# Dump of the selection scores and search state to DRAM from the attention phase's sync queue

A Trainium2 kernel in raw Bass, reviewed for correctness before it was run.

## The reference

~~~python
import jax, jax.numpy as jnp
from jax import lax
import numpy as np
D_MODEL = 1024
BATCH = 1
SEQ = 1024
DEPTH = 2
DEC_BATCH = 1
DEC_SEQ = 32
PAST_LEN = 512
CHUNK = 64
N_MIXERS = 2
N_ATT = (DEPTH + N_MIXERS - 1) // N_MIXERS
N_REC = DEPTH // N_MIXERS
EPS = 1e-6
N_HEADS = 8
ATT_WIDTH = D_MODEL
HEAD_DIM = ATT_WIDTH // N_HEADS
N_KV_HEADS = 2
GROUP = N_HEADS // N_KV_HEADS
KV_WIDTH = N_KV_HEADS * HEAD_DIM
IDX_HEADS = 8
IDX_DIM = 128
MAX_SELECT = 256
QBLK = 128
ROPE_THETA = 10000.0
ATT_SCALE = HEAD_DIM ** -0.5
IDX_SCALE = (IDX_HEADS * IDX_DIM) ** -0.5
ATT_IN = 2 * ATT_WIDTH + 2 * KV_WIDTH + IDX_HEADS * IDX_DIM + IDX_DIM + IDX_HEADS
REC_HEADS = 8
REC_DK = 128
REC_DV = D_MODEL // REC_HEADS
REC_KW = REC_HEADS * REC_DK
REC_WIDTH = REC_HEADS * REC_DV
REC_IN = 2 * REC_KW + 2 * REC_WIDTH
kernel_name = 'dsa_hgrn2_streaming_step'
def split_cols(p, sizes):
    out = []
    off = 0
    for s in sizes:
        out.append(p[..., off:off + s])
        off += s
    return out
def rmsnorm(x, w):
    xf = x.astype(jnp.float32)
    y = xf * lax.rsqrt(jnp.mean(xf * xf, axis=-1, keepdims=True) + EPS)
    return (y * w.astype(jnp.float32)).astype(x.dtype)
def rope(x, pos):
    half = x.shape[-1] // 2
    inv = ROPE_THETA ** (-jnp.arange(half, dtype=jnp.float32) / half)
    ang = pos.astype(jnp.float32)[:, None] * inv[None, :]
    cos = jnp.cos(ang)[None, :, None, :]
    sin = jnp.sin(ang)[None, :, None, :]
    xf = x.astype(jnp.float32)
    x1, x2 = xf[..., :half], xf[..., half:]
    return jnp.concatenate([x1 * cos - x2 * sin, x2 * cos + x1 * sin], axis=-1).astype(x.dtype)
def attn_project(hn, w_in, pos):
    B, L, _ = hn.shape
    p = hn @ w_in
    q, k, v, z, qi, ki, wi = split_cols(p, [ATT_WIDTH, KV_WIDTH, KV_WIDTH, ATT_WIDTH, IDX_HEADS * IDX_DIM, IDX_DIM, IDX_HEADS])
    q = rope(q.reshape(B, L, N_HEADS, HEAD_DIM), pos)
    k = rope(k.reshape(B, L, N_KV_HEADS, HEAD_DIM), pos)
    v = v.reshape(B, L, N_KV_HEADS, HEAD_DIM)
    qi = rope(qi.reshape(B, L, IDX_HEADS, IDX_DIM), pos)
    ki = rope(ki.reshape(B, L, 1, IDX_DIM), pos)[:, :, 0]
    return q, k, v, z, qi, ki, wi
def dsa_attend(q, qi, wi, q_pos, k, v, ki, k_pos, n_sel):
    B, T = q.shape[:2]
    f32 = jnp.float32
    idx_logits = jnp.einsum('bthd,bsd->bths', qi.astype(f32), ki.astype(f32))
    score = jnp.einsum('bth,bths->bts', wi.astype(f32) * IDX_SCALE, jax.nn.relu(idx_logits))
    q_chunk = q_pos // CHUNK
    admissible = (k_pos[None, :] // CHUNK) <= q_chunk[:, None]
    score = jnp.where(admissible[None], score, -jnp.inf)
    _, sel = lax.top_k(score, n_sel)
    valid = (k_pos[sel] // CHUNK) <= q_chunk[None, :, None]
    take = jax.vmap(lambda rows, ids: rows[ids])
    k_sel = take(k, sel)
    v_sel = take(v, sel)
    qg = q.reshape(B, T, N_KV_HEADS, GROUP, HEAD_DIM)
    logits = jnp.einsum('btkgd,btskd->btkgs', qg, k_sel).astype(f32) * ATT_SCALE
    logits = jnp.where(valid[:, :, None, None, :], logits, -jnp.inf)
    probs = jax.nn.softmax(logits, axis=-1).astype(v.dtype)
    o = jnp.einsum('btkgs,btskd->btkgd', probs, v_sel)
    return o.reshape(B, T, N_HEADS, HEAD_DIM)
def attn_out(o, z, w_out):
    B, L = o.shape[:2]
    return (o.reshape(B, L, ATT_WIDTH) * jax.nn.silu(z)) @ w_out
def attn_prompt(hn, w_in, w_out):
    B, L, _ = hn.shape
    pos = jnp.arange(L, dtype=jnp.int32)
    q, k, v, z, qi, ki, wi = attn_project(hn, w_in, pos)
    n_sel = min(MAX_SELECT, L // 4)
    def block(b):
        start = b * QBLK
        sl = lambda a: lax.dynamic_slice_in_dim(a, start, QBLK, axis=1)
        qpos = start + jnp.arange(QBLK, dtype=jnp.int32)
        return dsa_attend(sl(q), sl(qi), sl(wi), qpos, k, v, ki, pos, n_sel)
    o = lax.map(block, jnp.arange(L // QBLK, dtype=jnp.int32))
    o = jnp.moveaxis(o, 0, 1).reshape(B, L, N_HEADS, HEAD_DIM)
    return attn_out(o, z, w_out), k, v, ki
def attn_sample(hn, w_in, w_out, ck, cv, cki):
    B, T, _ = hn.shape
    past = ck.shape[1]
    pos = past + jnp.arange(T, dtype=jnp.int32)
    q, k, v, z, qi, ki, wi = attn_project(hn, w_in, pos)
    k_all = jnp.concatenate([ck.astype(k.dtype), k], axis=1)
    v_all = jnp.concatenate([cv.astype(v.dtype), v], axis=1)
    ki_all = jnp.concatenate([cki.astype(ki.dtype), ki], axis=1)
    k_pos = jnp.arange(past + T, dtype=jnp.int32)
    n_sel = min(MAX_SELECT, (past + T) // 4)
    o = dsa_attend(q, qi, wi, pos, k_all, v_all, ki_all, k_pos, n_sel)
    return attn_out(o, z, w_out), k, v, ki
def rec_project(hn, w_in, lb):
    B, L, _ = hn.shape
    p = hn @ w_in
    q, fp, vi, z = split_cols(p, [REC_KW, REC_KW, REC_WIDTH, REC_WIDTH])
    f = lb + (1.0 - lb) * jax.nn.sigmoid(fp.astype(jnp.float32))
    q = jax.nn.silu(q.astype(jnp.float32)).reshape(B, L, REC_HEADS, REC_DK)
    g = jnp.log(f).reshape(B, L, REC_HEADS, REC_DK)
    k = (1.0 - f).reshape(B, L, REC_HEADS, REC_DK)
    v = vi.astype(jnp.float32).reshape(B, L, REC_HEADS, REC_DV)
    return q, k, v, g, z
def rec_chunk(S0, q, k, v, g):
    C = q.shape[1]
    b = jnp.cumsum(g, axis=1)
    causal = jnp.tril(jnp.ones((C, C), dtype=bool))
    diff = jnp.minimum(b[:, :, None] - b[:, None, :], 0.0)
    decay = jnp.where(causal[None, :, :, None, None], jnp.exp(diff), 0.0)
    scores = jnp.einsum('bthk,bshk,btshk->bhts', q, k, decay)
    o = jnp.einsum('bhts,bshv->bthv', scores, v) + jnp.einsum('bthk,bhkv->bthv', q * jnp.exp(b), S0)
    b_last = b[:, -1]
    S = jnp.exp(b_last)[..., None] * S0 + jnp.einsum('bshk,bshv->bhkv', k * jnp.exp(b_last[:, None] - b), v)
    return o, S
def rec_out(o, z, gnorm, w_out, dtype):
    B, L = o.shape[:2]
    o = o * lax.rsqrt(jnp.mean(o * o, axis=-1, keepdims=True) + EPS) * gnorm.astype(jnp.float32)
    o = o.reshape(B, L, REC_WIDTH) * jax.nn.silu(z.astype(jnp.float32))
    return o.astype(dtype) @ w_out
def rec_prompt(hn, w_in, w_out, gnorm, lb):
    B, L, _ = hn.shape
    q, k, v, g, z = rec_project(hn, w_in, lb)
    S0 = jnp.zeros((B, REC_HEADS, REC_DK, REC_DV), jnp.float32)
    n = L // CHUNK
    to_chunks = lambda a: jnp.moveaxis(a.reshape((B, n, CHUNK) + a.shape[2:]), 1, 0)
    def step(S, xs):
        o, S = rec_chunk(S, *xs)
        return S, o
    S, o = lax.scan(step, S0, (to_chunks(q), to_chunks(k), to_chunks(v), to_chunks(g)))
    o = jnp.moveaxis(o, 0, 1).reshape(B, L, REC_HEADS, REC_DV)
    return rec_out(o, z, gnorm, w_out, hn.dtype), S.astype(hn.dtype)
def rec_sample(hn, w_in, w_out, gnorm, lb, S0):
    q, k, v, g, z = rec_project(hn, w_in, lb)
    o, S = rec_chunk(S0.astype(jnp.float32), q, k, v, g)
    return rec_out(o, z, gnorm, w_out, hn.dtype), S.astype(S0.dtype)
def setup_inputs(seed: int = 0) -> dict:
    key = jax.random.key(seed)
    ks = jax.random.split(key, 14)
    nrm = lambda kk, shape, scale: jax.random.normal(kk, shape, jnp.float32) * scale
    return {
        'x_prompt': nrm(ks[0], (BATCH, SEQ, D_MODEL), 1.0),
        'x_sample': nrm(ks[1], (DEC_BATCH, DEC_SEQ, D_MODEL), 1.0),
        'cache_k': nrm(ks[2], (N_ATT, DEC_BATCH, PAST_LEN, N_KV_HEADS, HEAD_DIM), 1.0),
        'cache_v': nrm(ks[3], (N_ATT, DEC_BATCH, PAST_LEN, N_KV_HEADS, HEAD_DIM), 1.0),
        'cache_kidx': nrm(ks[4], (N_ATT, DEC_BATCH, PAST_LEN, IDX_DIM), 1.0),
        'state_rec': nrm(ks[5], (N_REC, DEC_BATCH, REC_HEADS, REC_DK, REC_DV), 0.3),
        'norm_w': 1.0 + nrm(ks[6], (DEPTH, D_MODEL), 0.02),
        'final_norm_w': 1.0 + nrm(ks[7], (D_MODEL,), 0.02),
        'att_w_in': nrm(ks[8], (N_ATT, D_MODEL, ATT_IN), D_MODEL ** -0.5),
        'att_w_out': nrm(ks[9], (N_ATT, ATT_WIDTH, D_MODEL), ATT_WIDTH ** -0.5),
        'rec_w_in': nrm(ks[10], (N_REC, D_MODEL, REC_IN), D_MODEL ** -0.5),
        'rec_w_out': nrm(ks[11], (N_REC, REC_WIDTH, D_MODEL), REC_WIDTH ** -0.5),
        'rec_gnorm_w': 1.0 + nrm(ks[12], (N_REC, REC_HEADS, REC_DV), 0.02),
        'rec_lb_logits': nrm(ks[13], (N_REC, REC_KW), 0.5),
    }
def reference(x_prompt, x_sample, cache_k, cache_v, cache_kidx, state_rec, norm_w, final_norm_w,
              att_w_in, att_w_out, rec_w_in, rec_w_out, rec_gnorm_w, rec_lb_logits):
    p_lb = jax.nn.softmax(rec_lb_logits.astype(jnp.float32), axis=0)
    lb = jnp.cumsum(p_lb, axis=0) - p_lb[0]
    h = x_prompt
    kp, vp, kip, sp = [], [], [], []
    for i in range(DEPTH):
        j = i // N_MIXERS
        hn = rmsnorm(h, norm_w[i])
        if i % N_MIXERS == 0:
            out, k, v, ki = attn_prompt(hn, att_w_in[j], att_w_out[j])
            kp.append(k)
            vp.append(v)
            kip.append(ki)
        else:
            out, s = rec_prompt(hn, rec_w_in[j], rec_w_out[j], rec_gnorm_w[j], lb[j])
            sp.append(s)
        h = h + out
    y_prompt = rmsnorm(h, final_norm_w)
    h = x_sample
    ks_, vs_, kis_, ss_ = [], [], [], []
    for i in range(DEPTH):
        j = i // N_MIXERS
        hn = rmsnorm(h, norm_w[i])
        if i % N_MIXERS == 0:
            out, k, v, ki = attn_sample(hn, att_w_in[j], att_w_out[j], cache_k[j], cache_v[j], cache_kidx[j])
            ks_.append(k)
            vs_.append(v)
            kis_.append(ki)
        else:
            out, s = rec_sample(hn, rec_w_in[j], rec_w_out[j], rec_gnorm_w[j], lb[j], state_rec[j])
            ss_.append(s)
        h = h + out
    y_sample = rmsnorm(h, final_norm_w)
    k_prompt = jnp.stack(kp)
    v_prompt = jnp.stack(vp)
    kidx_prompt = jnp.stack(kip)
    state_rec_prompt = jnp.stack(sp)
    k_sample = jnp.stack(ks_)
    v_sample = jnp.stack(vs_)
    kidx_sample = jnp.stack(kis_)
    state_rec_sample = jnp.stack(ss_)
    return (y_prompt, y_sample, k_prompt, v_prompt, kidx_prompt, state_rec_prompt,
            k_sample, v_sample, kidx_sample, state_rec_sample)
_drawn_inputs = setup_inputs
def setup_inputs(seed=0):
    import zlib
    import numpy as np
    out = dict(_drawn_inputs(seed))
    spreads = {}
    factors = {'state_rec': 7.621, 'final_norm_w': 2.863, 'rec_gnorm_w': 5.538}
    for name, (base, spread) in spreads.items():
        noise = np.random.default_rng([zlib.crc32(name.encode()), seed]).standard_normal(out[name].shape)
        drawn = base * np.exp(spread * noise) if base else spread * noise
        out[name] = __import__('jax').numpy.asarray(drawn.astype(out[name].dtype))
    for name, factor in factors.items():
        out[name] = (out[name] * factor).astype(out[name].dtype)
    return out
~~~

## The kernel before

This version passed the check below.

Parts that the change does not touch are left out, as marked.

~~~python
from contextlib import ExitStack
import numpy as np
import concourse.bass as bass
from concourse import mybir
ALU = mybir.AluOpType
ACT = mybir.ActivationFunctionType
AX = mybir.AxisListType
F32 = mybir.dt.float32
F32R = mybir.dt.float32r
BF16 = mybir.dt.bfloat16
U32 = mybir.dt.uint32
U8 = mybir.dt.uint8
P = 128
D = 1024
KT = D // P
SEQ, DEC, PAST = 1024, 32, 512
T = SEQ + DEC
NT = (T + P - 1) // P
SAMPLE = NT - 1
CW = T // 3
EPS = 1e-6
HEADS, KVH, GROUP, HD = 8, 2, 4, 128
IH = 8
ATT_SCALE = HD ** -0.5
IDX_SCALE = (IH * 128) ** -0.5
SEL_PROMPT, SEL_SAMPLE = 256, (PAST + DEC) // 4
BLK = 64
KEYS_S = PAST + DEC
FAR = -3.0e38
OFF = 1.0e30
Q0, K0, V0, Z0, QI0, KI0, WI0 = 0, 1024, 1280, 1536, 2560, 3584, 3712
VW = KVH * HD + IH
W_SLOTS = 3
TILES = [KI0] + [QI0 + P * i for i in range(IH)] + [K0 + P * i for i in range(KVH)]
for _i in range(HEADS):
    TILES += [Q0 + P * _i, Z0 + P * _i]
RH, DK, DV = 8, 128, 128
REC_Q, REC_F, REC_V, REC_Z = range(4)
REC_TILES = [(_part, _head) for _head in range(RH) for _part in (REC_F, REC_Q, REC_V, REC_Z)]
REC_SLOTS = 3
LEVELS = 6
G_FLOOR = 1.0e-19
def rows(t):
    return DEC if t == SAMPLE else P
def span(t):
    return slice(t * P, t * P + rows(t))
def keys(t):
    return KEYS_S if t == SAMPLE else P * (t + 1)
class Space:
    def __init__(self, nc, start):
        self.nc, self.at = nc, start
    def __call__(self, name, shape, dt=F32):
        t = self.nc.alloc_sbuf_tensor_at(name, shape, dt, offset=self.at)
        size = (2 if dt == BF16 else 4) * int(np.prod(shape[1:]))
        self.at += (size + 31) // 32 * 32
        return t
BIG = KT * T * 4
def build(nc, io):
    with ExitStack() as ctx:
        def sem(name):
            return ctx.enter_context(nc.semaphore(name))
        ps = [ctx.enter_context(nc.psum_tensor(f"bank{i}", [P, 512], F32)) for i in range(4)]
        wide = ctx.enter_context(nc.psum_tensor("wide", [P, 4, 512], F32))
        space = Space(nc, (nc.sbuf_base + 31) // 32 * 32)
        ident = space("ident", [P, P])
        columns = space("columns", [P, 4, KT])
        half = space("minus_half", [P, 1])
        stats = space("stats", [P, 3, NT])
        hi_at, lo_at, third_at = (space.at + i * BIG for i in range(3))
        rest_at = space.at + 3 * BIG
        S = dict(io=io, sem=sem, ps=ps, wide=wide, ident=ident, columns=columns, half=half, stats=stats,
                 lo_at=lo_at, third_at=third_at, rest_at=rest_at)
        S["hn_hi"] = Space(nc, hi_at)("hn_hi", [P, KT, T], F32R)
        S["hn_lo"] = Space(nc, lo_at)("hn_lo", [P, KT, T], F32R)
        S["gT"] = Space(nc, third_at)("qiT_zT_gT", [P, KT, T])
        S["pT"] = Space(nc, hi_at)("pT", [P, 2, 8, GROUP, P])
        S["wf_raw"] = Space(nc, hi_at)("wf_raw", [P, KT, D])
        S["wf_lo"] = Space(nc, hi_at)("wf_lo", [P, KT, D], F32R)
        S["wf_hi"] = Space(nc, lo_at)("wf_hi", [P, KT, D], F32R)
        S["rw_raw"] = Space(nc, third_at)("rw_raw", [P, REC_SLOTS, KT, P])
        S["rw_lo"] = Space(nc, third_at)("rw_lo", [P, REC_SLOTS, KT, P], F32R)
        S["rw_hi"] = Space(nc, third_at + REC_SLOTS * KT * P * 4)("rw_hi", [P, REC_SLOTS, KT, P], F32R)
        S["rec_raw_in"] = [sem(f"rec_raw_in{i}") for i in range(REC_SLOTS)]
        S["rec_hi_done"], S["rec_lo_done"] = sem("rw_hi"), sem("rw_lo")
        S["q_dram"] = nc.dram_tensor("q_rotated", (HEADS, HD, T), F32, kind="Internal").ap()
        S["h_dram"] = nc.dram_tensor("residual", (T, D), F32, kind="Internal").ap()
        S["g_dram"] = nc.dram_tensor("gated", (RH, DV, T), F32, kind="Internal").ap()
        space = Space(nc, rest_at)
        S["kT"] = space("kT", [P, KVH, T])
        S["kiT"] = space("kiT", [P, T])
        S["v"] = space("v", [P, NT, KVH * HD])
        S["kTs"] = space("kT_sample", [P, KVH, KEYS_S])
        S["cv"] = space("cache_v", [P, PAST // P, KVH * HD])
        S["score_at"] = space.at
        S["score"] = space("score", [P, sum(keys(t) for t in range(2, NT))])
        S["open"] = space("open_mask", [P, 3 * P])
        v_at = space.at - (3 * P + sum(keys(t) for t in range(2, NT)) - PAST // P * 384) * 4
        S["wv_raw"] = Space(nc, v_at)("wv_raw", [P, KT, VW])
        S["wv_lo"] = Space(nc, v_at)("wv_lo", [P, KT, VW], F32R)
        w_at = space.at
        S["w_raw"] = space("w_raw", [P, W_SLOTS, KT, P])
        S["w_lo"] = Space(nc, w_at)("w_lo", [P, W_SLOTS, KT, P], F32R)
        S["w_hi"] = space("w_hi", [P, W_SLOTS, KT, P], F32R)
        S["q_first"] = Space(nc, space.at)("q_first", [P, 2, HEADS, P])
        S["cos"] = space("cos", [P, T])
        S["sin"] = space("sin", [P, T])
        S["wo_at"] = w_at
        S["wo_raw"] = Space(nc, w_at)("wo_raw", [P, KT, D])
        S["wo_lo"] = Space(nc, w_at)("wo_lo", [P, KT, D], F32R)
        assert w_at + KT * D * 4 <= space.at
        ni = NT - 2
        S["counts"] = space("counts", [P, 2 * ni])
        S["limits"] = space("limits", [P, 3, ni])
        S["sel"] = space("select_state", [P, 5, ni])
        S["bits"] = space("bits", [P, 3, ni], U32)
        S["marks_at"] = space.at
        S["marks"] = space("marks", [P, 2, D], BF16)
        S["ranks"] = space("ranks", [P, D])
        S["wo_hi0_at"] = space.at
        parts = Space(nc, S["marks_at"])
        S["kiT_lo"], S["kiTs_hi"] = parts("kiT_lo", [P, T], F32R), parts("kiTs_hi", [P, KEYS_S], F32R)
        assert parts.at <= space.at
        S["wo_hi"] = [Space(nc, at)(f"wo_hi{n}", [P, KT, 512], F32R) for n, at in enumerate((space.at, rest_at))]
        S["wo_hi_done"], S["wo_lo_done"] = sem("wo_hi"), sem("wo_lo")
        S["raw_in"] = [sem(f"raw_in{i}") for i in range(W_SLOTS)]
        S["w_hi_done"], S["w_lo_done"] = sem("w_hi"), sem("w_lo")
        S["tables_in"], S["cache_in"] = sem("tables_in"), sem("cache_in")
        layers(nc, S, space)
def split_normed(dve, S, layer, bank, g, t, tr_ready, count, hi_done, lo_done, act_hi_done=None):
    r = rows(t)
    dve.wait_ge(tr_ready, count)
    x = bank.rearrange("p (k q) -> p k q", k=4)[:, :, 0:r]
    w = S["columns"][:, layer, 4 * g:4 * g + 4]
    hi = S["hn_hi"][:, 4 * g:4 * g + 4, span(t)]
    if act_hi_done:
        dve.wait_ge(act_hi_done, t + 1)
    else:
        own = count if layer else t + 1
        dve.tensor_tensor(hi, x, w.unsqueeze(2).to_broadcast([P, 4, r]), ALU.mult).then_inc(hi_done, 1)
        dve.wait_ge(hi_done, own)
    for k in range(4):
        last = dve.scalar_tensor_tensor(S["hn_lo"][:, 4 * g + k, span(t)], x[:, k], w[:, k:k + 1],
                                        hi[:, k].bitcast(F32), ALU.mult, ALU.subtract)
    last.then_inc(lo_done, 1)
def product(pe, out, left, right):
    passes = [(l, r) for k in range(KT) for l, r in ((left[0](k), right[0](k)), (left[0](k), right[1](k)),
                                                     (left[1](k), right[0](k)))]
    for n, (l, r) in enumerate(passes):
        last = pe.matmul(out, l, r, start=n == 0, stop=n == len(passes) - 1)
    return last
def out_weights_hi(act, S, c):
    (ks, cols), n = weight_pieces()[c], c // 2
    act.copy(S["wo_hi"][n][:, ks, :], S["wo_raw"][:, ks, cols]).then_inc(S["wo_hi_done"], 1)
def out_weights_lo(engine, S, c):
    (ks, cols), n = weight_pieces()[c], c // 2
    engine.wait_ge(S["wo_hi_done"], c + 1)
    engine.tensor_tensor(S["wo_lo"][:, ks, cols], S["wo_raw"][:, ks, cols], S["wo_hi"][n][:, ks, :].bitcast(F32),
                         ALU.subtract).then_inc(S["wo_lo_done"], 1)
def split_weights_hi(act, S, c):
    slot = c % W_SLOTS
    act.wait_ge(S["raw_in"][slot], 16 * (c // W_SLOTS + 1))
    act.copy(S["w_hi"][:, slot], S["w_raw"][:, slot]).then_inc(S["w_hi_done"], 1)
def split_weights_lo(pool, S, c):
    slot = c % W_SLOTS
    pool.wait_ge(S["w_hi_done"], c + 1)
    pool.tensor_tensor(S["w_lo"][:, slot], S["w_raw"][:, slot], S["w_hi"][:, slot].bitcast(F32),
                       ALU.subtract).then_inc(S["w_lo_done"], 1)
def token_block(t):
    return (slice(T - P, T), slice(P - DEC, P)) if t == SAMPLE else (span(t), slice(0, P))
def weight_pieces():
    return [(slice(4 * g, 4 * g + 4), slice(512 * n, 512 * (n + 1))) for n in range(2) for g in range(2)]
def output_product(pe, S, g_parts, w_parts, t, n, chunks):
    kinds = ((0, 0), (0, 1)) if t == SAMPLE else ((0, 0), (0, 1), (1, 0))
    for k in chunks:
        for x, y in kinds:
            last = pe.matmul(out_bank(S, t, n), g_parts[x][:, t % 2, k, :], w_parts[y][n][:, k, :],
                             start=k == 0 and (x, y) == kinds[0], stop=k == KT - 1 and (x, y) == kinds[-1])
    return last
def out_bank(S, t, n):
    return S["wide"][:, 2 + t, :] if t < 2 and n == 0 else S["ps"][(2 * t + n) % 4][:]
def norm_stats_pool(pool, stats, half, t, squares_ready, count, pool_order, rstd_ready):
    r = rows(t)
    pool.wait_ge(squares_ready, count)
    pool.tensor_scalar(stats[0:r, 1, t:t + 1], stats[0:r, 0, t:t + 1], 1.0 / D, EPS, ALU.mult,
                       ALU.add).then_inc(pool_order, 1)
    pool.wait_ge(pool_order, t + 1)
    pool.tensor_tensor(stats[0:r, 2, t:t + 1], stats[0:r, 1, t:t + 1], half[0:r, :],
                       ALU.pow).then_inc(rstd_ready, 1)
def token_rows(io, t):
    if t == SAMPLE:
        return io["x_sample"][0]
    return io["x_prompt"][0, span(t), :]
def cached_keys(score):
    return score[:, 0:PAST // P * 384].rearrange("p (b c) -> p b c", b=PAST // P)
def layers(nc, S, space):
    swapped = space("swapped", [P, 3, CW])
# ... lines 197 to 226 left out
def input_norm(nc, S):
# ... lines 228 to 236 left out
    FIRST_WEIGHT = 3
# ... lines 238 to 245 left out
    KV = KVH * HD
    def sync(sp):
# ... lines 248 to 266 left out
        for name in ("cos", "sin", "limits"):
            sp.dma_start(S[name][:], io[name]).then_inc(S["tables_in"], 16)
        ck = cached_keys(S["score"])
        sp.dma_start(ck[:, :, 0:256], io["cache_k"][0, 0].rearrange("(b p) h d -> p b (h d)", p=P)).then_inc(S["cache_in"], 16)
        sp.dma_start(ck[:, :, 256:384], io["cache_kidx"][0, 0].rearrange("(b p) d -> p b d", p=P)).then_inc(S["cache_in"], 16)
# ... lines 272 to 383 left out
def attention_project(nc, S):
    io, sem, ps, wide, hn = S["io"], S["sem"], S["ps"], S["wide"], (S["hn_hi"], S["hn_lo"])
    zT, kT, kiT, v, ident, q_dram = S["gT"], S["kT"], S["kiT"], S["v"], S["ident"], S["q_dram"]
    kTs, cv, score, opened = S["kTs"], S["cv"], S["score"], S["open"]
    w_in = io["att_w_in"][0].rearrange("(k p) c -> p k c", p=P)
    qiT = zT[:, 0:2]
# ... lines 390 to 395 left out
    for t in itiles:
        at[t] = off
        off += keys(t)
    score_groups = [[(0, 2), (0, 3), (0, 4), (1, 4)], [(0, 5), (1, 5), (0, 6), (1, 6)],
                    [(0, 7), (1, 7), (0, SAMPLE), (1, SAMPLE)]]
    units, split_after = [], {}
    for c, col in enumerate(tiles):
        for part in range(3):
# ... lines 404 to 407 left out
            else:
# ... lines 409 to 412 left out
                if 2 <= c <= IH + 1:
                    units += [("score", c - 2, piece, t) for piece, t in score_groups[part]]
    N = len(units)
    dves = [u[0] == "rope" for u in units]
    n_act = list(range(N + 1))
    n_dve = [sum(dves[:i]) for i in range(N + 1)]
    n_rope = [sum(u[0] in ("rope", "q") for u in units[:i]) for i in range(N + 1)]
    n_q = [sum(u[0] == "q" for u in units[:i]) for i in range(N + 1)]
    n_score = [sum(u[0] == "score" for u in units[:i]) for i in range(N + 1)]
    last_of_tile = {u[1]: i for i, u in enumerate(units) if u[0] != "score"}
    after = {}
    for c in range(SLOTS, len(tiles)):
        projected = [i for i, u in enumerate(units) if u[0] != "score" and u[1] == c - SLOTS + 1]
        after.setdefault(projected[1], []).append(c)
    after_pool = {i + (units[i + 1][0] == "score"): cs for i, cs in after.items()}
    BITS, PACE = 31, 5000
    rope_last = max(i for i, u in enumerate(units) if u[0] == "rope")
# ... lines 430 to 446 left out
    KIS_AFTER = 5
# ... lines 448 to 458 left out
    k_tr, k_out, stored, open_done = sem("k_tr"), sem("k_out"), [sem("stored0"), sem("stored1")], sem("open_done")
    v_stored = sem("v_stored")
    raw, w_hi, w_lo = S["w_raw"], S["w_hi"], S["w_lo"]
    w = (w_hi, w_lo)
    counts, limits, sel, bits, marks, ranks = (S[n] for n in ("counts", "limits", "sel", "bits", "marks", "ranks"))
    cos, sin = S["cos"], S["sin"]
    swapped, relu, wi, kiTs = S["swapped"], S["relu"], S["wi"], S["kiTs"]
    NI = len(itiles)
    SIGNED = (itiles.index(6), itiles.index(7))
    signs = S["signs"]
    k_rows = ranks[:, 0:768].rearrange("p (s c) -> p s c", s=2)
    ck = cached_keys(score)
    if True:
        def sync(sp):
# ... lines 473 to 492 left out
            for c in range(SLOTS, len(tiles) + SLOTS):
# ... lines 494 to 497 left out
                if c == SLOTS:
                    sp.wait_ge(v_read, NT)
                    sp.dma_start(io["v_prompt"][0, 0].rearrange("(t p) h d -> p t (h d)", p=P), v[:, 0:SAMPLE, :]).then_inc(v_stored, 16)
                    sp.dma_start(io["v_sample"][0, 0].rearrange("t h d -> t (h d)"), v[0:DEC, SAMPLE, :]).then_inc(v_stored, 16)
                for i in range(done, last_of_tile[c - SLOTS] + 1):
                    if i in rows_before:
# ... lines 504 to 507 left out
        def rows_stored(engine):
            engine.wait_ge(stored[0], 32 * ((NT + 1) // 2))
            engine.wait_ge(stored[1], 32 * (NT // 2))
        S["rows_stored"], S["v_stored"], S["open_done"], S["cache_out"] = rows_stored, v_stored, open_done, cache_out
        S["units_read"], S["ropes_read"], S["k_rows_out"] = (act_read, n_act[N]), (dve_read, n_dve[N]), k_out
        def tensor(pe):
# ... lines 514 to 531 left out
            for i, (kind, c, part, target) in enumerate(units):
# ... lines 533 to 541 left out
                bank = ps[i % 4]
                if kind != "score" and c > seen:
                    seen = c
                    pe.wait_ge(lo_done, seen + 1)
# ... lines 546 to 548 left out
                else:
                    t, n = target, keys(target)
                    size = n if n <= 512 else n // 2
                    if units[i - 1][0] != "score":
                        pe.wait_ge(idx_lo_done, 1 + 3 * (c + 1) + (2 if (part, t) == score_groups[0][0] else 3))
                    of_keys = [x[:, part * size:(part + 1) * size] for x in (kis if t == SAMPLE else ki)]
# ... lines 555 to 559 left out
        def scalar(act):
# ... lines 561 to 570 left out
            def count_signs(step):
                act.wait_ge(proposed, step + 1)
                for i in SIGNED:
                    t = itiles[i]
                    act.activation(signs[0:rows(t), 0:keys(t)], score[0:rows(t), at[t]:at[t] + keys(t)], ACT.Sign,
                                   bias=bits[0:rows(t), (step + 1) % 2, i:i + 1].bitcast(F32), scale=-1.0,
                                   accum_out=counts[0:rows(t), i:i + 1]).then_inc(act_counted, 1)
                    act.wait_ge(act_counted, len(SIGNED) * step + SIGNED.index(i) + 1)
            counted = 0
            for i, (kind, c, part, target) in enumerate(units):
# ... lines 581 to 599 left out
                else:
                    s, r, n = n_score[i], rows(target), keys(target)
                    size = n if n <= 512 else n // 2
                    if s >= 2:
# ... lines 604 to 660 left out
        def vector(dve):
# ... lines 662 to 669 left out
            def tile(i, t):
                return score[0:rows(t), at[t]:at[t] + keys(t)]
            def close(t):
                if t != SAMPLE:
                    step(dve.memset(score[0:BLK, at[t] + keys(t) - BLK:at[t] + keys(t)], FAR))
            def flat(j):
                return sel[:, j, :]
            def begin():
                link(dve.memset(counts[:, NI:2 * NI], 0.0))
                link(dve.memset(counts[:, 0:NI], 2.0 * KEYS_S * P))
                step(dve.memset(sel[:], 0.0))
                link(dve.memset(bits[:], 0))
                for t in itiles:
                    close(t)
# ... lines 684 to 687 left out
            def turn():
# ... lines 689 to 692 left out
                for i, t in enumerate(itiles):
                    step(dve.tensor_scalar(sel[:, 3, i:i + 1], flat(2)[:, i:i + 1], -2.0 if i in SIGNED else -1.0,
                                           keys(t) + 1.0, ALU.mult, ALU.add))
                for i, t in enumerate(itiles):
                    r = rows(t)
                    step(dve.tensor_scalar(tile(i, t), tile(i, t), sel[0:r, 1, i:i + 1], None, ALU.mult))
                dve.wait_ge(order, n_order)
                for t in itiles:
                    close(t)
                dve.wait_ge(order, n_order)
            def count(i, t, bound, op, first):
                r = rows(t)
                dve.wait_ge(order, n_order - (i > 0))
                step(dve.tensor_scalar(marks[0:r, i % 2, 0:keys(t)], tile(i, t), bound, 0.0, op, ALU.add,
                                       accum_out=counts[0:r, first + i:first + i + 1]))
            def search(n):
                old, new = bits[:, n % 2, :], bits[:, (n + 1) % 2, :]
                def propose():
                    dve.tensor_scalar(new, old, 1 << (BITS - 1 - n), None, ALU.bitwise_or).then_inc(proposed, 1)
                    dve.wait_ge(proposed, n + 1)
                def decide():
                    dve.wait_ge(order, n_order)
                    dve.wait_ge(act_counted, len(SIGNED) * (n + 1))
                    link(dve.tensor_tensor(bits[:, 2, :], counts[:, 0:NI], flat(3), ALU.is_ge))
                    link(dve.copy_predicated(new, bits[:, 2, :], old))
                propose()
                for i, t in enumerate(itiles):
                    if i not in SIGNED:
                        count(i, t, bits[0:rows(t), (n + 1) % 2, i:i + 1].bitcast(F32), ALU.is_lt, 0)
                decide()
            def next_float():
                found, up = bits[:, BITS % 2, :], bits[:, (BITS + 1) % 2, :]
                link(dve.tensor_scalar(up, found, 0x7F800000, None, ALU.bitwise_and))
                link(dve.tensor_scalar(up.bitcast(F32), up.bitcast(F32), 2.0 ** -23, None, ALU.mult))
                link(dve.tensor_tensor(up.bitcast(F32), found.bitcast(F32), up.bitcast(F32), ALU.add))
                link(dve.memset(counts[:, 0:NI], 0.0))
                for i in SIGNED:
                    t = itiles[i]
                    count(i, t, bits[0:rows(t), (BITS + 1) % 2, i:i + 1].bitcast(F32), ALU.is_ge, 0)
                dve.wait_ge(order, n_order)
                link(dve.tensor_tensor(bits[:, 2, :], counts[:, 0:NI], flat(2), ALU.is_ge))
                for i in range(NI):
                    if i not in SIGNED:
                        step(dve.memset(bits[:, 2, i:i + 1], 0))
                dve.wait_ge(order, n_order)
                link(dve.copy_predicated(found, bits[:, 2, :], up))
            dve.wait_ge(const_in, 48)
            work = [begin, turn]
            begun = False
            for i, (kind, c, part, target) in enumerate(units):
                if kind == "rope":
                    dve.wait_ge(act_read, n_act[i + 1])
                    dst = rotated(i)
                    dve.tensor_tensor(dst, ps[i % 4][:, 0:CW], cos[:, part * CW:(part + 1) * CW],
                                      ALU.mult).then_inc(dve_read, 1)
                elif kind == "score":
                    s, r, n, h = n_score[i], rows(target), keys(target), c
                    size = n if n <= 512 else n // 2
                    dst = score[0:r, at[target] + part * size:at[target] + (part + 1) * size]
                    if s == 0:
                        dve.wait_ge(v_read, NT)
                        dve.wait_ge(cache_tr, 3)
                    dve.wait_ge(act_read, n_act[i + 1])
                    if h == 0:
                        dve.tensor_scalar(dst, relu[0:r, s % 2, 0:size], wi[0:r, target, h:h + 1], None,
                                          ALU.mult).then_inc(scored, 1)
                    else:
                        dve.wait_ge(scored, s)
                        dve.scalar_tensor_tensor(dst, relu[0:r, s % 2, 0:size], wi[0:r, target, h:h + 1], dst,
                                                 ALU.mult, ALU.add).then_inc(scored, 1)
                if i in split_after:
                    rope = split_after[i]
                    hi, lo = halves(rope)
                    dve.wait_ge(idx_hi_done, split_count(rope))
                    dve.tensor_tensor(lo, rotated(rope), hi.bitcast(F32), ALU.subtract).then_inc(idx_lo_done, 1)
                if i == KIS_AFTER:
                    dve.wait_ge(idx_hi_done, kis_count)
                    dve.tensor_tensor(kis[1][:], kiTs[:], kis[0][:].bitcast(F32), ALU.subtract).then_inc(idx_lo_done, 1)
                if kind != "score" and n_score[i] == n_score[N]:
                    if not begun:
                        begun = True
                        dve.wait_ge(scored, n_score[i])
                    if kind == "rope" and work:
                        work.pop(0)()
            for n in range(BITS):
                search(n)
            next_float()
    return dict(sync=sync, tensor=tensor, scalar=scalar, gpsimd=gpsimd, vector=vector)
def attention(nc, S):
    sem, ps, wide, pT, q_dram = S["sem"], S["ps"], S["wide"], S["pT"], S["q_dram"]
    gT, kT, v, ident = S["gT"], S["kT"], S["v"], S["ident"]
    kTs, cv, score, opened = S["kTs"], S["cv"], S["score"], S["open"]
    items = [(t, h) for t in range(NT) for h in range(HEADS)]
    N, LAG, RING = len(items), 4, 5
    masks, off = {0: opened[:, 0:P], 1: opened[:, P:3 * P]}, 0
    for t in range(2, NT):
        masks[t] = score[0:rows(t), off:off + keys(t)]
        off += keys(t)
    def banks(i):
        n = (keys(items[i][0]) + P - 1) // P
        return [(a, min(4, n - a)) for a in range(0, n, 4)]
    first_bank = [sum(len(banks(j)) for j in range(i)) for i in range(N + 1)]
    def key_rows(t, j):
        return DEC if t == SAMPLE and j == PAST // P else P
    keys_done = sem("sample_keys_done")
    logits_ready, logits_read, exp_done = sem("logits_ready"), sem("logits_read"), sem("exp_done")
    probs_ready, pT_ready, pT_out = sem("probs_ready"), sem("pT_ready"), sem("pT_out")
    mixed, gated, order, inv_done = sem("mixed"), sem("gated"), sem("mark_order"), sem("inv_done")
    counts, limits, sel, bits, marks, ranks = (S[n] for n in ("counts", "limits", "sel", "bits", "marks", "ranks"))
    logits = wide[:].rearrange("p (s b) c -> p s (b c)", s=2)
    q_in, wo_in = [sem("q_in0"), sem("q_in1")], sem("wo_in")
    w_out = S["io"]["att_w_out"][0].rearrange("(k p) c -> p k c", p=P)
    space = Space(nc, S["lo_at"])
    probs = space("probs", [P, RING, SEQ])
    low = space("low", [P, 3, N])
    q_next = space("q_tile", [P, 2, HEADS, P])
    S["marks_read"] = (logits_read, N - HEADS + 1)
    q_in_first = [sem("q_in_first0"), sem("q_in_first1")]
    def queries(t):
        return (S["q_first"] if t < 2 else q_next)[:, t % 2]
    def wait_queries(engine, t):
        if t < 2:
            engine.wait_ge(q_in_first[t], 16)
        else:
            engine.wait_ge(q_in[t % 2], 16 * (t // 2))
    if True:
        def sync(sp):
            for t in range(NT):
                if t == 2:
                    sp.wait_ge(logits_ready, 1)
                elif t >= 4:
                    sp.wait_ge(logits_ready, HEADS * (t - 1))
                sp.dma_start(queries(t)[:, :, 0:rows(t)],
                             q_dram[:, :, span(t)].rearrange("h p t -> p h t")).then_inc(
                                 q_in_first[t] if t < 2 else q_in[t % 2], 16)
                if t == 3:
                    sp.wait_ge(logits_ready, 2 * HEADS)
                    for ks, cols in weight_pieces():
                        sp.dma_start(S["wo_raw"][:, ks, cols], w_out[:, ks, cols]).then_inc(wo_in, 16)
            S["rows_stored"](sp)
            sp.wait_ge(S["v_stored"], 32)
            sp.wait_ge(wo_in, 64)
        def gpsimd(pool):
            def divide(i):
                t, h = items[i]
                r, n = rows(t), keys(t)
                pool.wait_ge(inv_done, i + 1)
                pool.tensor_scalar(probs[0:r, i % RING, 0:n], probs[0:r, i % RING, 0:n], low[0:r, 2, i:i + 1], None,
                                   ALU.mult).then_inc(probs_ready, 1)
            pool.tensor_copy(kTs[:, :, PAST:], kT[:, :, SEQ:T]).then_inc(keys_done, 1)
            for i in range(N):
                divide(i)
        def tensor(pe):
            def multiply(i):
                t, h = items[i]
                n = keys(t)
                if t == SAMPLE:
                    pe.wait_ge(keys_done, 1)
                if i >= 2:
                    pe.wait_ge(logits_read, i - 1)
                if h == 0:
                    wait_queries(pe, t)
                src = kTs if t == SAMPLE else kT
                for a in range(0, n, 512):
                    e = min(n, a + 512)
                    last = pe.matmul(logits[0:rows(t), i % 2, a:e], queries(t)[:, h, 0:rows(t)],
                                     src[:, h // GROUP, a:e], start=True, stop=True)
                last.then_inc(logits_ready, 1)
            def transpose(i):
                t, h = items[i]
                r = rows(t)
                pe.wait_ge(probs_ready, i + 1)
                for u, (a, n) in enumerate(banks(i), first_bank[i]):
                    if u >= 2:
                        pe.wait_ge(pT_out, u - 1)
                    for j in range(a, a + n):
                        kr = key_rows(t, j)
                        last = pe.transpose(ps[u % 2][0:kr, (j - a) * P:(j - a) * P + r],
                                            probs[0:r, i % RING, j * P:j * P + kr], ident[0:r, 0:r])
                    last.then_inc(pT_ready, 1)
            def mix(g, quarter):
                t, h = items[4 * g]
                kv, r = h // GROUP, rows(t)
                if quarter == 0:
                    pe.wait_ge(pT_out, first_bank[4 * g + 4])
                    if g >= 2:
                        pe.wait_ge(gated, g - 1)
                n = (keys(t) + P - 1) // P
                for j in range((n * quarter + 3) // 4, (n * (quarter + 1) + 3) // 4):
                    kr = key_rows(t, j)
                    src = cv[:, j] if t == SAMPLE and j < PAST // P else v[0:kr, SAMPLE if t == SAMPLE else j]
                    last = pe.matmul(ps[2 + g % 2][:, 0:4 * r].rearrange("p (g q) -> p g q", g=4),
                                     src[:, kv * HD:(kv + 1) * HD], pT[0:kr, g % 2, j, :, 0:r],
                                     start=j == 0, stop=j == n - 1)
                    if j == n - 1:
                        last.then_inc(mixed, 1)
            pe.wait_ge(S["k_rows_out"], NT)
            pe.wait_ge(S["cache_out"], 3)
            for i in range(N + LAG + 4):
                if i == LAG:
                    pe.wait_ge(*S["units_read"])
                    pe.wait_ge(*S["ropes_read"])
                if i < N:
                    multiply(i)
                if 0 <= i - LAG < N:
                    transpose(i - LAG)
                if i >= N:
                    if i == N:
                        pe.wait_ge(logits_read, N)
                    S["early_out"](pe, i - N)
                if i >= LAG + 4:
                    mix((i - LAG - 4) // 4, (i - LAG) % 4)
            pe.wait_ge(gated, 2 * NT)
        def vector(dve):
            n_order = 0
            def link(instruction):
                nonlocal n_order
                n_order += 1
                instruction.then_inc(order, 1)
                dve.wait_ge(order, n_order)
            def marking(t):
                i, r, n, x = t - 2, rows(t), keys(t), masks[t]
                sign, bound, left = (sel[0:r, j, i:i + 1] for j in (1, 3, 4))
                above, on, rank = marks[0:r, 0, 0:n], marks[0:r, 1, 0:n], ranks[0:r, 0:n]
                def start():
                    link(dve.tensor_tensor(bound, bits[0:r, 1, i:i + 1].bitcast(F32), sign, ALU.mult))
                    link(dve.tensor_scalar(x, x, sign, None, ALU.mult))
                    if t != SAMPLE:
                        link(dve.memset(x[0:BLK, n - BLK:n], FAR))
                return [
                    start,
                    lambda: link(dve.tensor_scalar(above, x, bound, 0.0, ALU.is_gt, ALU.add,
                                                   accum_out=counts[0:r, i:i + 1])),
                    lambda: link(dve.tensor_scalar(on, x, bound, None, ALU.is_equal)),
                    lambda: link(dve.tensor_tensor(left, limits[0:r, 0, i:i + 1], counts[0:r, i:i + 1], ALU.subtract)),
                    lambda: link(dve.tensor_tensor_scan(rank, on, on, 0.0, ALU.add, ALU.max)),
                    lambda: link(dve.scalar_tensor_tensor(rank, rank, left, on, ALU.is_le, ALU.mult)),
                    lambda: link(dve.scalar_tensor_tensor(rank, rank, 1.0, above, ALU.subtract, ALU.add)),
                    lambda: link(dve.tensor_scalar(x, rank, OFF, None, ALU.mult)),
                ]
            def shift(i):
                t, h = items[i]
                r, n = rows(t), keys(t)
                dve.wait_ge(logits_ready, i + 1)
                if i >= RING:
                    dve.wait_ge(pT_ready, first_bank[i - RING + 1])
                dve.tensor_tensor_reduce(out=probs[0:r, i % RING, 0:n], in0=logits[0:r, i % 2, 0:n],
                                         in1=masks[t], scale=-ATT_SCALE, scalar=3.0e38, op0=ALU.add,
                                         op1=ALU.min, accum_out=low[0:r, 0, i:i + 1]).then_inc(logits_read, 1)
            def gate(g):
                t, h = items[4 * g]
                dve.wait_ge(mixed, g + 1)
                dve.tensor_tensor(gT[:, h:h + 4, span(t)],
# ... lines 946 to 970 left out
        def scalar(act):
            for i in range(N + LAG):
                if i < N:
                    t, h = items[i]
                    r, n = rows(t), keys(t)
                    act.wait_ge(logits_read, i + 1)
                    act.activation(probs[0:r, i % RING, 0:n], probs[0:r, i % RING, 0:n], ACT.Exp, scale=-1.0,
# ... lines 978 to 1150 left out
def recurrence(nc, S):
    io, sem, ps, wide, hn = S["io"], S["sem"], S["ps"], S["wide"], (S["hn_hi"], S["hn_lo"])
    g_dram, ident, columns, half = S["g_dram"], S["ident"], S["columns"], S["half"]
    SLOTS = REC_SLOTS
    PER_HEAD = 12
# ... lines 1156 to 1180 left out
    by_act = [u[0] in ("k_T", "v_T", "out") for u in products]
    n_act = [sum(by_act[:i]) for i in range(len(products) + 1)]
    n_dve = [i - n for i, n in enumerate(n_act)]
    def states_done(head):
# ... lines 1185 to 1194 left out
    STORED = RH - 2
# ... lines 1196 to 1240 left out
    EARLY = RH - 1
# ... lines 1242 to 1790 left out
INPUTS = ["x_prompt", "x_sample", "cache_k", "cache_v", "cache_kidx", "state_rec", "norm_w", "final_norm_w",
          "att_w_in", "att_w_out", "rec_w_in", "rec_w_out", "rec_gnorm_w", "rec_lb_logits"]
OUTPUTS = [("y_prompt", (1, SEQ, D)), ("y_sample", (1, DEC, D)), ("k_prompt", (1, 1, SEQ, KVH, HD)),
# ... lines 1794 to 1816 left out
def kernel(**inputs):
# ... lines 1818 to 1823 left out
    for name, a in given.items():
        arrays[f"in_{name}"] = a
        io[name] = nc.dram_tensor(f"in_{name}", a.shape, mybir.dt.from_np(a.dtype), kind="ExternalInput").ap()
    for name, shape in OUTPUTS:
        io[name] = nc.dram_tensor(f"out_{name}", shape, F32, kind="ExternalOutput").ap()
# ... lines 1829 to 1832 left out
~~~

## The change

The change adds three internal DRAM tensors. Near the end of the attention phase the sync queue copies the masked scores, the threshold search's bit patterns and the selection state into them, so that the top-k selection can be inspected. The copies are issued once the logits of all prompt tiles have been produced, and the queue waits for them before it goes on. The attention computation itself is left as it was.

~~~diff
--- before.py
+++ after.py
@@ -81,8 +81,11 @@
         S["rw_lo"] = Space(nc, third_at)("rw_lo", [P, REC_SLOTS, KT, P], F32R)
         S["rw_hi"] = Space(nc, third_at + REC_SLOTS * KT * P * 4)("rw_hi", [P, REC_SLOTS, KT, P], F32R)
         S["rec_raw_in"] = [sem(f"rec_raw_in{i}") for i in range(REC_SLOTS)]
         S["rec_hi_done"], S["rec_lo_done"] = sem("rw_hi"), sem("rw_lo")
+        S["dbg"] = nc.dram_tensor("dbg", (P, sum(keys(t) for t in range(2, NT))), F32, kind="Internal").ap()
+        S["dbg2"] = nc.dram_tensor("dbg2", (P, 21), F32, kind="Internal").ap()
+        S["dbg3"] = nc.dram_tensor("dbg3", (P, 35), F32, kind="Internal").ap()
         S["q_dram"] = nc.dram_tensor("q_rotated", (HEADS, HD, T), F32, kind="Internal").ap()
         S["h_dram"] = nc.dram_tensor("residual", (T, D), F32, kind="Internal").ap()
         S["g_dram"] = nc.dram_tensor("gated", (RH, DV, T), F32, kind="Internal").ap()
         space = Space(nc, rest_at)
@@ -831,8 +834,13 @@
                         sp.dma_start(S["wo_raw"][:, ks, cols], w_out[:, ks, cols]).then_inc(wo_in, 16)
             S["rows_stored"](sp)
             sp.wait_ge(S["v_stored"], 32)
             sp.wait_ge(wo_in, 64)
+            sp.wait_ge(logits_ready, N - 8)
+            sp.dma_start(S["dbg"], S["score"][:]).then_inc(S["v_stored"], 16)
+            sp.dma_start(S["dbg2"], S["bits"][:].rearrange("p a b -> p (a b)").bitcast(F32)).then_inc(S["v_stored"], 16)
+            sp.dma_start(S["dbg3"], S["sel"][:].rearrange("p a b -> p (a b)")).then_inc(S["v_stored"], 16)
+            sp.wait_ge(S["v_stored"], 80)
         def gpsimd(pool):
             def divide(i):
                 t, h = items[i]
                 r, n = rows(t), keys(t)
~~~

## The check

The check is the build for the chip, then a run in the instruction-level simulator with its race detector on. The run must end, and the outputs must be finite and agree with the reference within bounds. The ways it can end:

A. it passes
B. a data race: two accesses to the same memory (SBUF, PSUM or DRAM) that nothing orders, a PSUM bank conflict among them
C. a semaphore race: a wait that different increments can meet, or an increment or clear that is not ordered with a wait and can change what the wait sees
D. deadlock or hang: instructions wait on each other for ever, whether the build finds the cycle, the simulator stops, or the run times out
E. NaN or inf turns up in an output or on the way
F. wrong values: finite, but they differ from the reference by more than the check allows
G. a read of memory that was never written or still holds another tile's data, or an access out of bounds
H. the build refuses the kernel: no space, an operand or instruction that the hardware rules do not allow, or a check of the builder such as low-precision accumulation
I. the chip stops the program with an error

## The review, before the run

The three copies add no arithmetic. The risk lies in what orders their SBUF reads against the engines that own those buffers.

**Gate value.** `N = len(items)` is 9 * 8 = 72, so `sp.wait_ge(logits_ready, N - 8)` waits for 64. That is the completion of `multiply(63)`, the last head of tile 7. Before it, PE waits `pe.wait_ge(logits_read, i - 1)`, which is 62, so `shift(61)` has finished. Nothing in this chain covers what DVE does after `shift(61)`.

**`score`, the least trusted place.** `masks[t]` for t >= 2 is a slice of `score`, and `marking(t)` rewrites it in place. `start` multiplies `x` by `sign`, and the last step is `dve.tensor_scalar(x, rank, OFF, None, ALU.mult)`. The list has eight steps and a tile has eight heads, which suggests one step of `marking(t + 1)` beside each `shift` of tile t. The loop is not shown.

`S["marks_read"] = (logits_read, N - HEADS + 1)` supports this reading: marking is taken as over only at `logits_read` 65, after `shift(64)`. On that schedule the sample tile's final write to `x` falls beside `shift(63)`. The copy of `S["score"][:]` covers sample columns 4224 to 4767 and has seen only `shift(61)`. DVE's write and the DMA's read of rows 0 to 31 would be unordered. `logits_ready` is a PE event and is too early to stand for DVE's marking; `logits_read >= 65` would cover it. The copy would be safe only if marking ran a full tile further ahead.

**Later writers of the region.** `sp.wait_ge(S["v_stored"], 80)` holds only the sync queue. A later phase's DVE, ACT or Pool write into the `score` area, gated only on compute semaphores, would be unordered with this 2.4 MB read. Those lines are not shown.

**Unwritten bytes.** The sample tile writes only 32 rows. Rows 32 to 127 of columns 4224 to 4767 have no visible writer. Cached keys take columns 0 to 1535. `wv_raw` starts at column 1536 and spans 8 * 264 = 2112 columns, ending at 3648. The dump may therefore carry NaN fill into `dbg`. Nothing reads `dbg`, but a check on DMA data could object.

**`sel` and `bits`.** Both are fully memset in `begin`, so they are initialised. `marking` writes `bound` in step 0 and `left` in step 3 for the sample tile. On the one-step-per-head schedule these fall by about `shift(59)`, before the gate. `bits` is only read during marking.

**Semaphore counts.** `v_stored` gets 32 from the two v stores. The sync queue waits for 32 before issuing the dumps, so no dump increment can meet an earlier wait for 32. Three more increments give 32 + 48 = 80, which matches the last wait. Safe.

**Deadlock.** All nine query loads and the `wo_raw` loads are issued before the new wait. PE reaches `multiply(63)` from queries already loaded, `logits_read` and the other engines' progress. `early_out` starts only at i = 72. No cycle is visible.

**Shapes and build.** `score` is 384 + 512 + 640 + 768 + 896 + 1024 + 544 = 4768 columns, and `dbg` uses the same sum. `bits` is 3 * 7 = 21 and `sel` is 5 * 7 = 35. The bitcast is between 4-byte types. The transfers are plain SBUF-to-DRAM copies on the sync queue, with no cast. Safe.

**Values.** No output reads the dump tensors, so the numerics are unchanged.

The main suspicion stays open: no shown line orders the sample tile's last marking write with the score dump.

A 0.19, B 0.60, C 0.02, D 0.02, E 0.07, F 0.01, G 0.07, H 0.01, I 0.01

Forecast: B

## The result

The version failed with a data race.

~~~text
RaceCondition: Single-core race (core 0)
WRITE(score_68) without proper synchronization with prior op READ(score_68) that updates v_stored to 48, but this WRITE only waited on v_stored >= 32. The prior op is SDMA packets on HWDGE queue of SP (qSPDynamicHW) engines 0,1,2,3,4,5,6,7,8,9,10,11,12,13,14,15 (#108 on engine 0).
Prior Instruction I-340 :  SP DMACopy wait:S[logits_ready]>=64 out=[dt.float32@dbg_set:[[4768, 128], [1, 4768]]] in=[dt.float32@score_68_set:[[4768, 128], [1, 4768]]] queue=qSPDynamicHW mode=Copy oob_is_err=True cce_op=AluOpType.bypass single_packet=False ant_dge_precooked=True  update:S[v_stored]+=16
Current Instruction I-14326 : DVE TensorScalarPtr out=[dt.float32@score_68_set+4224:[[4768, 32], [1, 544]]] in=[dt.float32@ranks_85_set:[[1024, 32], [1, 544]], 1000000000000000000000000000000] op0=AluOpType.mult reverse0=False op1=AluOpType.bypass reverse1=False apply_transpose=False is_tensor_scalar_addr=False is_scalar_tensor_tensor=False is_tensor_tensor_scan=False negate_second_output=False  update:S[mark_order]++1
~~~

## The repair

A later version passed the same check. Against the failing version:

~~~diff
--- before.py
+++ after.py
@@ -76,19 +76,19 @@
         S["pT"] = Space(nc, hi_at)("pT", [P, 2, 8, GROUP, P])
         S["wf_raw"] = Space(nc, hi_at)("wf_raw", [P, KT, D])
         S["wf_lo"] = Space(nc, hi_at)("wf_lo", [P, KT, D], F32R)
         S["wf_hi"] = Space(nc, lo_at)("wf_hi", [P, KT, D], F32R)
         S["rw_raw"] = Space(nc, third_at)("rw_raw", [P, REC_SLOTS, KT, P])
         S["rw_lo"] = Space(nc, third_at)("rw_lo", [P, REC_SLOTS, KT, P], F32R)
         S["rw_hi"] = Space(nc, third_at + REC_SLOTS * KT * P * 4)("rw_hi", [P, REC_SLOTS, KT, P], F32R)
         S["rec_raw_in"] = [sem(f"rec_raw_in{i}") for i in range(REC_SLOTS)]
         S["rec_hi_done"], S["rec_lo_done"] = sem("rw_hi"), sem("rw_lo")
-        S["dbg"] = nc.dram_tensor("dbg", (P, sum(keys(t) for t in range(2, NT))), F32, kind="Internal").ap()
+        S["dbg"] = nc.dram_tensor("dbg", (P, 4224), F32, kind="Internal").ap()
         S["dbg2"] = nc.dram_tensor("dbg2", (P, 21), F32, kind="Internal").ap()
         S["dbg3"] = nc.dram_tensor("dbg3", (P, 35), F32, kind="Internal").ap()
         S["q_dram"] = nc.dram_tensor("q_rotated", (HEADS, HD, T), F32, kind="Internal").ap()
         S["h_dram"] = nc.dram_tensor("residual", (T, D), F32, kind="Internal").ap()
         S["g_dram"] = nc.dram_tensor("gated", (RH, DV, T), F32, kind="Internal").ap()
         space = Space(nc, rest_at)
         S["kT"] = space("kT", [P, KVH, T])
         S["kiT"] = space("kiT", [P, T])
         S["v"] = space("v", [P, NT, KVH * HD])
@@ -829,23 +829,22 @@
                              q_dram[:, :, span(t)].rearrange("h p t -> p h t")).then_inc(
                                  q_in_first[t] if t < 2 else q_in[t % 2], 16)
                 if t == 3:
                     sp.wait_ge(logits_ready, 2 * HEADS)
                     for ks, cols in weight_pieces():
                         sp.dma_start(S["wo_raw"][:, ks, cols], w_out[:, ks, cols]).then_inc(wo_in, 16)
             S["rows_stored"](sp)
             sp.wait_ge(S["v_stored"], 32)
             sp.wait_ge(wo_in, 64)
-            sp.wait_ge(logits_ready, N - 8)
-            sp.dma_start(S["dbg"], S["score"][:]).then_inc(S["v_stored"], 16)
+            sp.wait_ge(gated, 2 * NT - 1)
             sp.dma_start(S["dbg2"], S["bits"][:].rearrange("p a b -> p (a b)").bitcast(F32)).then_inc(S["v_stored"], 16)
             sp.dma_start(S["dbg3"], S["sel"][:].rearrange("p a b -> p (a b)")).then_inc(S["v_stored"], 16)
-            sp.wait_ge(S["v_stored"], 80)
+            sp.wait_ge(S["v_stored"], 64)
         def gpsimd(pool):
             def divide(i):
                 t, h = items[i]
                 r, n = rows(t), keys(t)
                 pool.wait_ge(inv_done, i + 1)
                 pool.tensor_scalar(probs[0:r, i % RING, 0:n], probs[0:r, i % RING, 0:n], low[0:r, 2, i:i + 1], None,
                                    ALU.mult).then_inc(probs_ready, 1)
             pool.tensor_copy(kTs[:, :, PAST:], kT[:, :, SEQ:T]).then_inc(keys_done, 1)
             for i in range(N):
~~~

## Which parts matter

Each of these was run through the same check:

- only the part of the repair at lines 85 to 85 (from `S["dbg"] = nc.dram_tensor("dbg", (P, sum(keys(t) for t in range(2, NT)`) of the failing version: was refused by the build ("AssertionError: in_.size() = 610304, out.size() = 540672 in_.shape = (128, 4768), out.shape = (128, 4224) /   line 131, in build: layers(nc, S, space) /   line 210, in layers: @block.sync")
- only the part of the repair at lines 838 to 842 (from `sp.wait_ge(logits_ready, N - 8)`) of the failing version: passed the check

## Why

**The fault.** The failing version adds these lines to the sync queue of the attention phase:

`sp.wait_ge(logits_ready, N - 8)`
`sp.dma_start(S["dbg"], S["score"][:]).then_inc(S["v_stored"], 16)`

`N` is 9 * 8 = 72, so the wait is for 64, as the tool prints. `multiply(i)` raises `logits_ready` once per item, so the wait is met when item 63 finishes. Since 63 = 7 * 8 + 7, that is tile 7, head 7. PE issued that item after `pe.wait_ge(logits_read, i - 1)`, which is 62, so DVE is known to have finished `shift(61)` and no more.

The copy reads all 4768 columns of `score`. The prompt tiles 2 to 7 fill 384 + 512 + 640 + 768 + 896 + 1024 = 4224 of them. The sample tile holds columns 4224 to 4767 in 32 rows.

The refused write is at `score_68_set+4224`, 32 rows by 544 columns, with `ranks` as input and 1e30 as multiplier. That is the last step of `marking(SAMPLE)`: `dve.tensor_scalar(x, rank, OFF, None, ALU.mult)`.

**The missing order.** The write belongs to DVE and the gate to PE. The write only has to come before `shift(64)`, the first reader of the sample mask, and the gate proves only `shift(61)`. So the DMA may read while the write is still to come.

In the other direction, the copy moves `v_stored` from 32 to 48, and DVE had not learned of 48 when it made this write. The new `sp.wait_ge(S["v_stored"], 80)` directly holds only the sync queue. The message says exactly this: the write had waited for `v_stored >= 32` only. The lines that brought DVE to 32 are left out.

The loop that calls the marking steps is also left out, so the trip beside which this write falls is not shown. The message needs only that it is unordered with the copy.

**What the repair does.** The part at lines 838 to 842 passed alone. It deletes the score copy, raises the gate to `sp.wait_ge(gated, 2 * NT - 1)`, which is 17, and lowers the last wait to 64, which is 32 + 16 + 16. With the copy gone, the read that raced no longer exists. That removes this race rather than hiding it, at the price of the score dump itself.

The wait of 64 is bookkeeping: two dumps remain, and leaving it at 80 would ask for an increment that none of the shown lines makes.

The narrower `dbg` shape has nothing to do with the cure. Applied alone, it left a 610304-element source facing a 540672-element destination, and the build refused it. In the repaired version no shown line uses `dbg` any more.

**What the evidence does not settle.** Deleting the copy and moving the gate were never run apart. The simulator stopped at one race, so it is unknown whether the `sel` and `bits` copies would also have raced at the gate of 64. `marking` writes `bound` and `left` inside `sel`.

Keeping the score copy behind a DVE event is a candidate: `logits_read >= 65`, the count that `S["marks_read"]` uses. The first reader of the sample mask is item 64, and DVE's marking steps each wait on `order`. Not run. Rows 32 to 127 of the sample columns have no visible writer, so a copy of all 128 rows could still read bytes that were never written. Any later writer of the `score` region would also need to follow the copy's completion, and those lines are left out.

## On a chip

The read would be just as unordered on a chip, so the sample columns of `dbg` could hold scores from before the final marking write, or a mixture. The DMA only reads `score` and nothing shown reads `dbg`, so no kernel output should change. This rests on the code, with no chip run shown.

## The review in hindsight

The review named the cause and the letter. The deciding step was converting the gate into what it proves about DVE: 64 on `logits_ready` means `logits_read` 62, hence `shift(61)`, while `S["marks_read"]`, whose use is not shown, carries the count 65. It then picked out the sample tile's last write to `x`, columns 4224 to 4767 in rows 0 to 31, which is the write in the tool's message.

It also saw that `sp.wait_ge(S["v_stored"], 80)` holds only the sync queue, and the message reports that same gap. The placing of the write beside `shift(63)` was an inference over a loop that is left out; the review said so and weighed the letter accordingly. One sentence was too strong: to be ordered before the copy, the write needed to be over before `shift(61)`, not a full tile further ahead.

## What to carry to other kernels

A debugging copy is a reader like any other: check it against every engine that still writes the buffer, in both directions. Translate its gate into what it proves about the writer's own progress. Here a PE count of 64 proved only DVE's `shift(61)`, and the writer had work left after that. A wait placed on the issuing queue after the copy does not by itself hold back another engine's write.
